# A change to a kernel

A Trainium2 kernel in Tile. Each change is traced through the code before it is run; then its result is given, and at the end why.

## The inputs

From the reference program:

~~~python
D_MODEL = 1024
BATCH = 1
SEQ = 256
DEPTH = 2
N_MIXERS = 2
N_CONV_LAYERS = (DEPTH + N_MIXERS - 1) // N_MIXERS
N_ATTN_LAYERS = DEPTH // N_MIXERS
CONV_WIDTH = 3
N_HEADS = 16
N_KV_HEADS = 4
HEAD_DIM = D_MODEL // N_HEADS
GROUP = N_HEADS // N_KV_HEADS
WINDOW = 128
BLOCK = 128
NEG_INF = -1e30
N_BUCKETS = 32
MAX_DISTANCE = 128
PEER_HEADS = 8
N_KEYS = 128
N_EXPERTS = N_KEYS * N_KEYS
PEER_TOPK = 16
QUERY_DIM = 256
SUB_DIM = QUERY_DIM // 2
PEER_CHUNK = 128
RMS_EPS = 1e-6
kernel_name = "hybrid_conv_swa_peer_encoder"
_drawn_inputs = setup_inputs
def setup_inputs(seed: int = 0) -> dict:
    key = jax.random.key(seed)
    ks = jax.random.split(key, 20)
    D = D_MODEL
    nrm = lambda k, shape, scale: jax.random.normal(k, shape, jnp.float32) * scale
    qkv_cols = (N_HEADS + 2 * N_KV_HEADS) * HEAD_DIM
    return {
        "x": nrm(ks[0], (BATCH, SEQ, D), 1.0),
        "conv_norm_g": 1.0 + nrm(ks[1], (N_CONV_LAYERS, D), 0.02),
        "conv_w_in": nrm(ks[2], (N_CONV_LAYERS, D, 3 * D), D ** -0.5),
        "conv_w": nrm(ks[3], (N_CONV_LAYERS, CONV_WIDTH, D), CONV_WIDTH ** -0.5),
        "conv_w_out": nrm(ks[4], (N_CONV_LAYERS, D, D), D ** -0.5),
        "attn_norm_g": 1.0 + nrm(ks[5], (N_ATTN_LAYERS, D), 0.02),
        "attn_w_qkv": nrm(ks[6], (N_ATTN_LAYERS, D, qkv_cols), D ** -0.5),
        "attn_sink": nrm(ks[7], (N_ATTN_LAYERS, N_HEADS), 0.5),
        "attn_w_o": nrm(ks[8], (N_ATTN_LAYERS, N_HEADS * HEAD_DIM, D), (N_HEADS * HEAD_DIM) ** -0.5),
        "rel_bias": nrm(ks[9], (N_BUCKETS, N_HEADS), 0.1),
        "ffn_norm_g": 1.0 + nrm(ks[10], (DEPTH, D), 0.02),
        "peer_w_q": nrm(ks[11], (DEPTH, D, PEER_HEADS * QUERY_DIM), D ** -0.5),
        "peer_subkeys": nrm(ks[12], (DEPTH, PEER_HEADS, 2, N_KEYS, SUB_DIM), SUB_DIM ** -0.5),
        "peer_u": nrm(ks[13], (DEPTH, N_EXPERTS, D), D ** -0.5),
        "peer_v": nrm(ks[14], (DEPTH, N_EXPERTS, D), D ** -0.5),
        "final_norm_g": 1.0 + nrm(ks[15], (D,), 0.02),
    }
def setup_inputs(seed=0):
    import zlib
    import numpy as np
    out = dict(_drawn_inputs(seed))
    spreads = {}
    factors = {'attn_norm_g': 8.0,
     'attn_sink': 8.0,
     'rel_bias': 7.997,
     'ffn_norm_g': 8.0,
     'peer_w_q': 3.693,
     'peer_subkeys': 3.701,
     'peer_u': 4.061,
     'peer_v': 3.651,
     'final_norm_g': 2.877}
    for name, (base, spread) in spreads.items():
        noise = np.random.default_rng([zlib.crc32(name.encode()), seed]).standard_normal(out[name].shape)
        drawn = base * np.exp(spread * noise) if base else spread * noise
        out[name] = __import__('jax').numpy.asarray(drawn.astype(out[name].dtype))
    for name, factor in factors.items():
        out[name] = (out[name] * factor).astype(out[name].dtype)
    return out
~~~

## The kernel

This version passes the check below. Parts that the changes do not touch are left out, as marked.

~~~python
from collections import deque
from contextlib import ExitStack
import concourse.bass as bass
import concourse.tile as tile
from concourse import mybir
from concourse._compat import with_exitstack
F32 = mybir.dt.float32
F32R = mybir.dt.float32r
BF16 = mybir.dt.bfloat16
I32 = mybir.dt.int32
U32 = mybir.dt.uint32
AF = mybir.ActivationFunctionType
ALU = mybir.AluOpType
AX = mybir.AxisListType
P = 128
T = 256
D = 1024
NT = T // P
KC = D // P
HEADS = 16
HD = 64
TOPK = 16
PH = 8
NSUB = 2 * PH
HALF = 64
EPS = 1e-6
LOW = -3.4e38
NEG = -1e30
SET, SETS, MAIN, LINE, LATE = 32, 4, 160, 16, 64 + 36
FIRST, SPREAD, WARM = 20.0, 2.6, (6, 2, 2, 2, 4, 2)
class Background:
    def __init__(self, tc):
        self.tc = tc
        self.steps = deque()
        self.behind = None
        self.left = self.credit = 0.0
        self.calls = 1
    def plan(self, cost, calls):
        self.left, self.calls, self.credit = cost, calls, 0.0
    def cost(self):
        return sum(step[0] for step in self.steps)
    def add(self, cost, f, *a):
        self.steps.append((cost, f, a))
    def pump(self):
        self.credit += self.left / max(self.calls, 1)
        self.calls -= 1
        while self.steps and (self.credit > 0 or self.steps[0][0] == 0):
            self.step()
        self.credit = min(self.credit, 0.0)
    def step(self):
        cost, f, a = self.steps.popleft()
        self.credit -= cost
        self.left -= cost
        with self.tc.issue_after(self.behind):
            f(*a)
    def drain(self):
        while self.steps:
            self.step()
@with_exitstack
def trunk_kernel(
    ctx: ExitStack,
    tc: tile.TileContext,
    x: bass.AP,
    gains: bass.AP,
    last_gain: bass.AP,
    w_in: bass.AP,
    conv_w: bass.AP,
    w_out: bass.AP,
    w_qk: bass.AP,
    w_v: bass.AP,
    sink: bass.AP,
    w_o: bass.AP,
    relb: bass.AP,
    buckets: bass.AP,
    w_q: bass.AP,
    subk: bass.AP,
    u: bass.AP,
    v: bass.AP,
    out: bass.AP,
):
    nc = tc.nc
    V, S, G, PE = nc.vector, nc.scalar, nc.gpsimd, nc.tensor
    const = ctx.enter_context(tc.tile_pool(name="const", bufs=1))
    big = ctx.enter_context(tc.tile_pool(name="big", bufs=1))
    strm = ctx.enter_context(tc.tile_pool(name="strm", bufs=2))
    ps = ctx.enter_context(tc.tile_pool(name="ps", bufs=2, space=bass.MemoryType.PSUM))
    dram = ctx.enter_context(tc.tile_pool(name="dram", bufs=1, space=bass.MemoryType.DRAM))
    ctx_four = ctx.enter_context(ExitStack())
    bg = Background(tc)
    newest = []
    def matmul(*a, **k):
        newest[:] = [PE.matmul(*a, **k).ins]
        return newest[0]
    def transpose(*a):
        newest[:] = [PE.transpose(*a).ins]
        return newest[0]
    def in_turn():
        return tc.issue_after(newest[0])
    four = []
    def four_banks(pairs):
        if not four or four[1] != pairs:
            ctx_four.close()
            pool = tc.tile_pool(name="pairs" if pairs else "single", bufs=1, space=bass.MemoryType.PSUM)
            four[:] = [ctx_four.enter_context(pool), pairs]
        return four[0]
    def bank(tag, name):
        if tag == "acc":
            return four_banks(False).tile([P, 512], F32, tag=tag, name=name, bufs=4)
        return ps.tile([P, 512], F32, tag=tag, name=name, bufs=2)
    def two_banks(name):
        return four_banks(True).tile([P, 2, 512], F32, tag="pair", name=name, bufs=2)
    xs = const.tile([P, NT, D], F32, name="xs")
    for t in range(NT):
        for h in range(2):
            nc.sync.dma_start(xs[:, t, 512 * h : 512 * h + 512], x[P * t : P * t + P, 512 * h : 512 * h + 512])
    gain = const.tile([P, 4, KC], F32, name="gain")
    nc.scalar.dma_start(gain, gains)
    ident = const.tile([P, P], F32, name="ident")
    iota2 = const.tile([P, P, 2], BF16, name="iota2")
    iota16 = const.tile([P, TOPK, 2], BF16, name="iota16")
    G.iota(ident, pattern=[[1, P]], base=0, channel_multiplier=-1, allow_small_or_imprecise_dtypes=True)
    with tc.issue_after(V.tensor_scalar(ident, ident, 0.0, None, op0=ALU.is_equal).ins):
        V.tensor_scalar(gain, gain, -1.0 / 256.0, None, op0=ALU.mult)
    G.iota(iota16, pattern=[[1, TOPK], [0, 2]], base=0, channel_multiplier=0, allow_small_or_imprecise_dtypes=True)
    G.iota(iota2, pattern=[[1, P], [0, 2]], base=0, channel_multiplier=0, allow_small_or_imprecise_dtypes=True)
    token = const.tile([P, 1], F32, name="token")
    G.iota(token, pattern=[[0, 1]], base=0, channel_multiplier=1, allow_small_or_imprecise_dtypes=True)
    place_in_set = const.tile([P, 1], F32, name="place_in_set")
    for i in range(P // SET):
        G.iota(place_in_set[SET * i : SET * i + SET], pattern=[[0, 1]], base=0, channel_multiplier=1,
               allow_small_or_imprecise_dtypes=True)
    i1T = const.tile([P, P], BF16, name="i1T")
    i2T = const.tile([P, P], BF16, name="i2T")
    gT = const.tile([P, 3, P], BF16, name="gT")
    stat = const.tile([P, 16], F32, name="stat")
    yb = const.tile([P, T], F32, name="yb")
    far = yb[:, : SETS * 2 * SET].rearrange("p (s k) -> p s k", s=SETS)
    eps = const.tile([P, 1], F32, name="eps")
    V.memset(eps, EPS * D)
    blank = const.tile([P, P], F32, name="blank")
    V.memset(blank, 0.0)
    zeros = blank.bitcast(BF16)
    S.activation(stat[:, 10:11], eps, AF.Square)
    roomy = []
    def split_tile(src, spare=False, pieces=1):
        raw = strm.tile([P, D], F32, tag="raw", name="raw", bufs=4)
        hi = strm.tile([P, D], F32R, tag="hi", name="hi", bufs=3)
        if roomy:
            roomy[0] = not roomy[0]
            spare = roomy[0]
        lo = strm.tile([P, D], F32R, tag="oh2" if spare else "lo", name="lo", bufs=2)
        n = D // pieces
        for c in (slice(n * i, n * i + n) for i in range(pieces)):
            nc.sync.dma_start(raw[:, c], src[:, c])
            bg.rounded = (G.tensor_copy if pieces > 1 else S.copy)(hi[:, c], raw[:, c]).ins
            bg.behind = V.tensor_tensor(lo[:, c], raw[:, c], hi[:, c].bitcast(F32), ALU.subtract).ins
        return hi, lo
    def keep_warm(n):
        b = bank("u", "pwarm")
        for _ in range(n):
            matmul(
                b.rearrange("p (a c) -> p a c", a=2), zeros[:, :P], zeros[:, None, :].to_broadcast([P, 2, 256]),
                start=True, stop=True,
            )
    keep_warm(WARM[0])
    order = [w_in[i] for i in range(3 * KC)] + [w_out[i] for i in range(KC)]
    for layer in range(2):
        if layer == 1:
            order += [w_qk[KC], w_qk[KC + 1], w_qk[0], w_v[0], w_v[1]] + [w_qk[c] for c in range(1, 6)]
            order += [w_o[0], w_qk[6], w_o[1], w_qk[7]] + [w_o[c] for c in range(2, KC)]
        order += [w_q[layer, i] for i in range(NSUB)]
        order += [u[layer, i] for i in range(P)] + [v[layer, i] for i in range(P)]
    order = deque(order)
    ahead = deque()
    evicted = []
    def take(n=2):
        prefetch(n)
        return ahead.popleft()
    def prefetch(n, spare=False, pieces=1):
        while order and len(ahead) < n:
            with ExitStack() as held:
                for ins in evicted:
                    held.enter_context(tc.issue_after(ins))
                ahead.append(split_tile(order.popleft(), spare, pieces))
    def cols_product(dst, w, act, nth=None):
        hi, lo = (a.rearrange("p (k c) -> p k c", k=KC) for a in w)
        if nth == 1:
            turns = [(w, k, n) for w, n in ((hi, 0), (hi, 1), (lo, 0)) for k in range(KC)]
        else:
            turns = [(lo, k, 0) for k in range(KC)] + [(hi, k, n) for k in range(KC) for n in range(2)]
        for i, (w, k, n) in enumerate(turns):
            matmul(dst, w[:, k], act[:, k, T * n : T * n + T], start=(i == 0), stop=(i == 3 * KC - 1))
    def opened(dst, w, act):
        hi, lo = (a.rearrange("p (k c) -> p k c", k=KC) for a in w)
        def run(turns, start=False, stop=False):
            for i, (w, k, n) in enumerate(turns):
                with in_turn():
                    matmul(
                        dst, w[:, k], act[:, k, T * n : T * n + T],
                        start=start and i == 0, stop=stop and i == len(turns) - 1,
                    )
        run([(w, k, 0) for k in range(4) for w in (hi, lo)], start=True)
        yield
        run([turn for k in range(4, KC) for turn in ((hi, k - 4, 1), (hi, k, 0), (lo, k, 0))])
        run([(hi, k, 1) for k in range(4, KC)], stop=True)
    chain = []
    def after_chain():
        return tc.issue_after(chain[0]) if chain else ExitStack()
    def narrow(dst, act, nth=1):
        with after_chain():
            cols_product(dst, take(), act, nth)
        chain[:] = newest
    def first_pair(b, act):
        pair = [[a.rearrange("p (k c) -> p k c", k=KC) for a in take(2 - i)] for i in range(2)]
        turns = ((0, 0, 0), (0, 1, 0), (1, 0, 0), (0, 0, 1), (1, 0, 1), (1, 1, 0))
        for n, (i, w, low) in enumerate(turns):
            for k in range(KC):
                with after_chain():
                    chain[:] = [
                        matmul(
                            b[:, i, :T], pair[i][w][:, k], act[:, k, T * low : T * low + T],
                            start=n in (0, 2) and k == 0, stop=n in (3, 5) and k == KC - 1,
                        )
                    ]
    def wide_pair(b, act, between=None):
        pair = [[a.rearrange("p (k c) -> p k c", k=KC) for a in take(2 - i)] for i in range(2)]
        def part(i, low):
            for k in range(KC):
                with after_chain():
                    chain[:] = [
                        matmul(b[:, i, :T], pair[i][1][:, k], act[:, k, :T], start=False, stop=(k == KC - 1))
                        if low else matmul(b[:, i], pair[i][0][:, k], act[:, k], start=(k == 0), stop=False)
                    ]
        part(0, False)
        if between:
            with in_turn():
                between()
        if roomy:
            prefetch(1)
            bg.pump()
        part(1, False)
        if roomy:
            prefetch(2)
        else:
            bg.pump()
        part(0, True)
        prefetch(1)
        part(1, True)
        prefetch(2)
        bg.pump()
    def sum_of_parts(dst, b):
        S.copy(dst, b[:, :, T:])
        V.tensor_tensor(dst, b[:, :, :T], dst, ALU.add)
    def rows_product(acc, w, ah, al, first, between=None):
        hi, lo = w
        cols = [slice(512 * h, 512 * h + 512) for h in range(2)]
        for t in range(NT):
            for h in range(2):
                matmul(acc[t][h], ah[:, P * t : P * t + P], lo[:, cols[h]], start=first, stop=False)
        if between:
            between()
        for t in range(NT):
            for h in range(2):
                matmul(acc[t][h], ah[:, P * t : P * t + P], hi[:, cols[h]], start=False, stop=False)
                matmul(acc[t][h], al[:, P * t : P * t + P], hi[:, cols[h]], start=False, stop=False)
    def last_rows(acc, pairs):
        def one(t, h, c=slice(0, 512), to=None, between=None):
            for n, ((hi, lo), ah, al) in enumerate(pairs):
                for a, b in ((ah, lo), (ah, hi), (al, hi)):
                    if between and n and b is lo:
                        between()
                    ins = matmul(
                        acc[t][h][:, c] if to is None else to, a[:, P * t : P * t + P],
                        b[:, 512 * h + c.start : 512 * h + c.stop],
                        start=to is not None and a is ah and b is pairs[0][0][1],
                        stop=a is al and hi is pairs[-1][0][0],
                    )
            return ins
        return acc, one
    def accumulators(name):
        return [[bank("acc", f"{name}{t}{h}") for h in range(2)] for t in range(NT)]
    def add_to_x(acc, t, h):
        c = slice(512 * h, 512 * h + 512)
        return V.tensor_tensor(xs[:, t, c], acc[t][h], xs[:, t, c], ALU.add).ins
    def room_for_squares():
        return strm.tile([P, 512], BF16, tag="gates", name="squares", bufs=2)
    def squares_of(squares, t, h):
        return S.activation(
            squares, xs[:, t, 512 * h : 512 * h + 512], AF.Square, accum_out=stat[:, 2 * t + h : 2 * t + h + 1]
        ).ins
    def scale(t0, n):
        ss = stat[:, 2 * t0 : 2 * t0 + 2 * n].rearrange("p (t h) -> p t h", h=2)
        m, a, y = (stat[:, i + t0 : i + t0 + n] for i in (4, 6, 8))
        V.scalar_tensor_tensor(m, ss[:, :, 0], eps, ss[:, :, 1], op0=ALU.add, op1=ALU.add)
        V.tensor_scalar(y.bitcast(I32), m.bitcast(I32), -0.5, float(0x5F3759DF), op0=ALU.mult, op1=ALU.add)
        for c in (3.0, 12.0, 768.0):
            if n == 1:
                V.scalar_tensor_tensor(a, y, m, y, op0=ALU.mult, op1=ALU.mult)
            else:
                V.tensor_tensor(a, y, y, ALU.mult)
                V.tensor_tensor(a, a, m, ALU.mult)
            V.scalar_tensor_tensor(y, a, -c, y, op0=ALU.add, op1=ALU.mult)
        return y
    def turned_x(n, xn, last=None, opens=None):
        parts = [(t, h) for t in range(NT) for h in range(2)]
        banks = []
        def turn(i):
            t, h = parts[i]
            banks.append(bank("acc" if t else "g", "ptr").rearrange("p (k c) -> p k c", k=4))
            for j in range(4):
                k = 4 * h + j
                turned = transpose(banks[i][:, j], xs[:, t, P * k : P * k + P], ident)
            for j in range(4):
                k = 4 * h + j
                evicted[:] = [
                    S.activation(xn[:, k, P * t : P * t + P], banks[i][:, j], AF.Copy, scale=gain[:, n, k : k + 1]).ins
                ]
            return turned
        def low(i, j0=0, j1=4):
            t, h = parts[i]
            for j in range(j0, j1):
                k = 4 * h + j
                ins = V.scalar_tensor_tensor(
                    xn[:, k, T + P * t : T + P * t + P], banks[i][:, j], gain[:, n, k : k + 1],
                    xn[:, k, P * t : P * t + P].bitcast(F32), op0=ALU.mult, op1=ALU.subtract,
                ).ins
            return ins
        if last:
            acc, one = last
            one(*parts[0])
            add_to_x(acc, *parts[0])
            one(*parts[1])
            add_to_x(acc, *parts[1])
            prefetch(1, True)
            turn(0)
            one(*parts[2])
            added = add_to_x(acc, *parts[2])
            turn(1)
            with tc.issue_after(added):
                low(0)
            low(1, 0, 2)
            def third():
                with in_turn():
                    turn(2)
            one(*parts[3], between=third)
            added = add_to_x(acc, *parts[3])
            with tc.issue_after(added):
                low(1, 2, 4)
            product = opened(opens, ahead.popleft(), xn)
            next(product)
            with in_turn():
                turn(3)
            low(2)
            low(3)
            for _ in product:
                pass
            prefetch(1)
            evicted[:] = [bg.rounded]
        else:
            for i in range(4):
                with tc.issue_after(turn(i)):
                    keep_warm(WARM[1 + i])
                if i < 2:
                    ins = low(i)
            with tc.issue_after(ins):
                prefetch(1, False, 2)
            with tc.issue_after(bg.behind):
                low(2)
                low(3)
            prefetch(2)
        with tc.issue_after(evicted[0] if last else bg.rounded):
            squares = room_for_squares()
            for part in parts:
                squares_of(squares, *part)
        scale(0, NT)
        return xn
    def factors():
        b = bank("g", "pyb")
        for t in range(NT):
            transpose(b[:, P * t : P * t + P], stat[:, 8 + t : 9 + t].to_broadcast([P, P]), ident)
        S.copy(yb, b[:, :T])
    def times_factor(dst, b, n):
        V.tensor_tensor(
            dst, b if len(b.shape) == 3 else b.rearrange("p (a t) -> p a t", a=n), yb[:, None, :].to_broadcast([P, n, T]), ALU.mult
        )
    class Scratch:
        def __init__(self, tag, name, kb=64):
            self.t = big.tile([P, kb * 256], F32, tag=tag, name=name)
            self.at = 0
        def __call__(self, *shape, dtype=F32):
            n = 1
            for s in shape:
                n *= s
            a = self.t[:, self.at : self.at + n]
            self.at += n
            assert self.at <= self.t.shape[1], self.at
            if dtype != F32:
                a = a.bitcast(dtype)
            names = "abcd"[: len(shape)]
            if len(shape) > 1:
                a = a.rearrange(
                    f"p ({' '.join(names)}) -> p {' '.join(names)}", **dict(zip(names, shape))
                )
            return a
    def conv_mixer(sc):
        cw = sc(KC, 3)
        xn = turned_x(0, big.tile([P, KC, 2 * T], F32R, tag="xa", name="xn"))
        wait_for(nc.gpsimd.dma_start(cw, conv_w).ins, [bg.rounded])
        loaded = load_buckets(sc)
        z = big.tile([P, KC, 2 * T], F32R, tag="HB", name="z")
        ring = [(sc(2, T), sc(T + 2), sc(T)) for _ in range(2)]
        for _, ch, _ in ring:
            V.memset(ch, 0.0)
        def mixed(j, b0, b1):
            cs, ch, y = ring[j % 2]
            if 0 < j < KC - 1:
                sum_of_parts(cs, b0)
                V.tensor_tensor(cs, cs, yb[:, None, :].to_broadcast([P, 2, T]), ALU.mult)
            else:
                times_factor(cs, b0 if j else b0[:, :, :T], 2)
            V.tensor_tensor(ch[:, 1 : T + 1], cs[:, 0], cs[:, 1], ALU.mult)
            V.tensor_scalar(y, ch[:, 0:T], cw[:, j, 0:1], None, op0=ALU.mult)
            V.scalar_tensor_tensor(y, ch[:, 1 : T + 1], cw[:, j, 1:2], y, op0=ALU.mult, op1=ALU.add)
            V.scalar_tensor_tensor(y, ch[:, 2 : T + 2], cw[:, j, 2:3], y, op0=ALU.mult, op1=ALU.add)
            V.tensor_tensor(y, y, yb, ALU.mult)
            V.tensor_tensor(y, b1[:, :T], y, ALU.mult)
            S.copy(z[:, j, :T], y)
            V.tensor_tensor(z[:, j, T:], y, z[:, j, :T].bitcast(F32), ALU.subtract)
        for j in range(KC):
            roomy[:] = [True] if 0 < j < KC - 1 else []
            if j == 2:
                bias_rows(*loaded)
                blank_table()
            if j in (2, 4, 6):
                blank_part(nc.gpsimd, bg.behind)
            wide = 0 < j < KC - 1
            b0, b1 = two_banks("pconv") if j < KC - 1 else bank("u", "pconv"), None
            if wide:
                wide_pair(b0, xn, (lambda: (factors(), mixed(*left))) if j == 1 else None)
            else:
                if j == 0:
                    first_pair(b0, xn)
                else:
                    for i in range(2):
                        narrow(b0[:, T * i : T * i + T], xn, None)
            b1 = bank("g", "pgate")
            narrow(b1[:, :T], xn)
            if j == 0:
                left = j, b0, b1
            else:
                mixed(j, b0, b1)
        acc = accumulators("pout")
        for k in range(KC - 2):
            rows_product(acc, take(), z[:, k, :T], z[:, k, T:], k == 0)
            if k in (0, 3):
                blank_part(nc.gpsimd, bg.behind)
        return last_rows(acc, [(take(KC - k), z[:, k, :T], z[:, k, T:]) for k in (KC - 2, KC - 1)])
    table = dram.tile([P, P * P], F32, name="table")
    cells = table.rearrange("p (f o) -> (p f) o", o=1)
    far_tables = [dram.tile([P, P * SET], F32, name=f"far_table{i}") for i in range(1, SETS)]
    far_cells = [t.rearrange("p (f o) -> (p f) o", o=1) for t in far_tables]
    set_table = dram.tile([P, P * SET], F32, name="set_table")
    set_cells = set_table.rearrange("p (f o) -> (p f) o", o=1)
    ROWS = 2048
    blanked, blanks, group, far_group = [], deque(), ([], [], []), [[] for _ in far_tables]
    def wait_for(ins, others):
        for o in others:
            tc.add_manual_dep(
                ins, o.name, mybir.DependencyInfo(mybir.DependencyClass.Sync, mybir.DependencyReason.DATA),
                reason="transfers of one table in turn",
            )
    def blank_table():
        blanked[:] = [bg.behind]
        blanks.extend(table[:, ROWS * i : ROWS * i + ROWS] for i in range(P * P // ROWS))
    def blank_small_tables():
        assert HALF * SET == ROWS
        blanks.extend(set_table[:, ROWS * i : ROWS * i + ROWS] for i in range(P * SET // ROWS))
        blanks.extend(t[:, HALF * SET : HALF * SET + ROWS] for t in far_tables)
    def blank_part(queue, *behind):
        dst = blanks.popleft().rearrange("p (a c) -> p a c", c=P)
        ins = queue.dma_start(dst, blank[:, None, :].to_broadcast([P, ROWS // P, P])).ins
        wait_for(ins, [*blanked, *behind])
        blanked[:] = [ins]
    def additions(group, columns, to, places, gates, earlier, beside=()):
        new = [] if earlier else group[:]
        for k, c in enumerate(columns):
            def one():
                new.append(
                    nc.gpsimd.indirect_dma_start(
                        to, bass.IndirectOffsetOnAxis(ap=places[:, c : c + 1], axis=0), gates[:, c : c + 1], None,
                        compute_op=ALU.add,
                    ).ins
                )
            if earlier and k < 2:
                one()
                wait_for(new[k], earlier)
            else:
                with tc.issue_after(new[0]):
                    one()
            for g in [*beside, *new[:-1]]:
                tc.declare_no_dep(new[-1], g, reason="other cells")
        group[:] = new
    def far_additions(h, i, k0=0, k1=4, behind=()):
        own = far_group[i]
        additions(
            own, range(4 * h + k0, 4 * h + k1), far_cells[i], far[:, 1 + i, :SET].bitcast(U32), far[:, 1 + i, SET:],
            () if k0 else (own[:] if h else blanked[:]),
        )
        for ins in own[k0:]:
            wait_for(ins, behind)
    def set_additions(h):
        additions(
            group[2], range(4 * h, 4 * h + 4), set_cells, far[:, 0, :SET].bitcast(U32), far[:, 0, SET:],
            group[2][:] if h else blanked[:],
        )
    bias_dram = dram.tile([HEADS, 511], F32, name="bias_dram")
    def load_buckets(sc):
        oh = sc(511)[:33]
        rb, row = sc(HEADS)[:33], sc(511)[:HEADS]
        V.memset(rb[32:33], NEG)
        for to, t in ((rb[0:32], relb), (oh, buckets)):
            wait_for(nc.gpsimd.dma_start(to, t).ins, [bg.rounded])
        return oh, rb, row
    def bias_rows(oh, rb, row):
        b = bank("g", "pbias")
        matmul(b[:HEADS, :511], rb, oh, start=True, stop=True)
        V.tensor_scalar(row, b[:HEADS, 510::-1], -1.0, None, op0=ALU.mult)
        nc.gpsimd.dma_start(bias_dram, row)
    def load_bias(sc, part):
        if part == 0:
            sc.held = sc(HEADS, 384), sc(HEADS)
            nc.scalar.dma_start(sc.held[1], bass.AP(tensor=sink.tensor, offset=sink.offset, ap=[[0, P], [1, HEADS]]))
        h = 2 * part
        nc.scalar.dma_start(
            sc.held[0][:, h : h + 2],
            bass.AP(
                tensor=bias_dram.tensor,
                offset=bias_dram.offset + h * 511,
                ap=[[1, P], [511, 2], [1, 384]],
            ),
        )
    def attention(sc, last):
        bias, sk = sc.held
        qk = sc(10, T)
        vt = sc(NT, T)
        both = big.tile([P, 2, KC, 2 * T], F32R, tag="HB", name="xo")
        bk = bank("u", "pk")
        xn, o = turned_x(2, both[:, 0], last, bk[:, :T]), both[:, 1]
        ring = [(sc(2, 2, T + 1), sc(2, 2, 2, P), sc(2, 2, 2)) for i in range(3)]
        yq = sc(T)
        def all_values(i, bv):
            hi, lo = (a.rearrange("p (k c) -> p k c", k=4) for a in take())
            for t in range(NT):
                for k in range(4):
                    xh = xn[:, 4 * i + k, P * t : P * t + P]
                    xl = xn[:, 4 * i + k, T + P * t : T + P * t + P]
                    matmul(bv[t][:, :T], xh, lo[:, k], start=(i == 0 and k == 0), stop=False)
                    matmul(bv[t][:, :T], xh, hi[:, k], start=False, stop=False)
                    matmul(bv[t][:, :T], xl, hi[:, k], start=False, stop=(i == 1 and k == 3))
        def queries(c):
            b = bank("acc" if 4 <= c < 6 else "g", "pq")
            cols_product(b[:, :T], take(), xn)
            V.tensor_tensor(qk[:, c], b[:, :T], yq, ALU.mult)
        def scores(c):
            p, _, s = ring[c % 3]
            kc = KC + c // 4
            V.tensor_copy(p[:, :, :, T], sk[:, 2 * c : 2 * c + 2, None].to_broadcast([P, 2, NT]))
            b = [bank("u", "psc").rearrange("p (t k) -> p t k", t=2) for i in range(2)]
            for t in range(NT):
                for i in range(2):
                    r = slice(HD * i, HD * i + HD)
                    matmul(b[i][:, t], qk[r, c, P * t : P * t + P], qk[r, kc], start=True, stop=True)
            for t in range(NT):
                for i in range(2):
                    j0 = 383 - P * (1 - t)
                    h = 2 * c + i
                    V.tensor_tensor_reduce(
                        p[:, i, t, :T], b[i][:, t], bias[:, h, j0 : (j0 - T if j0 >= T else None) : -1],
                        1.0, sk[:, h : h + 1], ALU.add, ALU.min, s[:, 0, i, t : t + 1],
                    )
        def softened(c):
            p, _, s = ring[c % 3]
            for t in range(NT):
                for i in range(2):
                    S.activation(
                        p[:, i, t], p[:, i, t], AF.Exp, scale=-1.0, bias=s[:, 0, i, t : t + 1],
                        accum_out=s[:, 1, i, t : t + 1],
                    )
            V.reciprocal(s[:, 1], s[:, 1])
            for t in range(NT):
                V.tensor_scalar(p[:, 0, t], p[:, 0, t], s[:, 1, 0, t : t + 1], None, op0=ALU.mult)
            S.activation(p[:, 1, 0], p[:, 1, 0], AF.Copy, scale=s[:, 1, 1, 0:1])
            V.tensor_scalar(p[:, 1, 1], p[:, 1, 1], s[:, 1, 1, 1:2], None, op0=ALU.mult)
        def turned(c):
            p, pt, _ = ring[c % 3]
            for i in range(2):
                bt = bank("u" if c >= KC - 3 else "g", "ppt").rearrange("p (t k q) -> p t k q", t=2, k=2)
                for t in range(NT):
                    for kt in range(NT):
                        transpose(bt[:, t, kt], p[:, i, t, P * kt : P * kt + P], ident)
                copied[:] = [S.copy(pt[:, i], bt).ins]
        def values(c):
            _, pt, _ = ring[c % 3]
            po = bank("g", "po")
            for t in range(NT):
                for kt in range(NT):
# ... lines 607 to 618 left out
        def project(c, between=None):
            if c == 0:
                acc[:] = accumulators("pwo")
            rows_product(acc, take(), o[:, c, :T], o[:, c, T:], c == 0, between)
        def do(f, c, *a):
            with in_turn():
                f(c, *a)
        cols_product(bk[:, T:], take(), xn, 1)
        b0 = bank("u", "pq")
        with in_turn():
            cols_product(b0[:, :T], take(), xn)
        pair = [bank("acc", f"pv{t}") for t in range(NT)]
        all_values(0, pair)
        with in_turn():
            factors()
        with tc.issue_after(evicted[0]):
            copied[:] = [S.activation(stat[:, 10:11], eps, AF.Exp).ins]
        V.tensor_scalar(yq, yb, -1.0 / 8.0, None, op0=ALU.mult)
        times_factor(qk[:, KC:], bk, 2)
        V.tensor_tensor(qk[:, 0], b0[:, :T], yq, ALU.mult)
        with in_turn():
            all_values(1, pair)
        do(queries, 1)
        for t in range(NT):
            S.activation(vt[:, t], pair[t][:, :T], AF.Copy, scale=stat[:, 8 + t : 9 + t])
        for s in range(KC + 3):
            if s in (0, 2, 4, 6, 8):
# ... lines 646 to 664 left out
    def peer(layer, last, meanwhile):
        sc = Scratch("HB", f"route{layer}")
        sk = sc(NSUB, P)
        with tc.issue_after(blanked[-1]):
            loaded = nc.gpsimd.dma_start(sk, subk[layer]).ins
        bq = bank("u", "pq")
        xr = turned_x(1 + 2 * layer, big.tile([P, KC, 2 * T], F32R, tag="HA", name=f"xr{layer}"), last, bq[:, :T])
        xn = big.tile([P, KC, 2 * T], F32R, tag="xa", name="xn")
# ... lines 673 to 675 left out
        sc.at = 32 * T
# ... lines 677 to 683 left out
        line, col = sc(P, dtype=U32), sc(P, dtype=U32)
# ... lines 685 to 692 left out
        def normed(k):
            w = whole[(k // 2) % 2]
            c = slice(k, k + 2)
            V.tensor_tensor(w, xr[:, c, :T].bitcast(F32), xr[:, c, T:].bitcast(F32), ALU.add)
            V.tensor_tensor(w, w, yb[:, None, :].to_broadcast([P, 2, T]), ALU.mult)
            S.copy(xn[:, c, :T], w)
            V.tensor_tensor(xn[:, c, T:], w, xn[:, c, :T].bitcast(F32), ALU.subtract)
        def best16(vals, idx, src, spare):
            V.max(vals[:, 0:8], src)
            V.max_index(idx[:, 0:8], vals[:, 0:8], src)
            V.match_replace(spare, vals[:, 0:8], src, LOW)
            V.max(vals[:, 8:16], spare)
            V.max_index(idx[:, 8:16], vals[:, 8:16], spare)
        def side(t, c):
            turn[0] += 1
            best16(sv[:, t, c], si[:, t, c], scores[t][:, c], rest[turn[0] % 4])
        def candidates(t, h0, h1):
# ... lines 710 to 713 left out
            V.tensor_tensor(
                to[:, :, 0:2].rearrange("p h r c -> p h (r c)"), b, a[:, :, 0:1].to_broadcast([P, n, TOPK]), ALU.add
            )
            V.tensor_tensor(
                to[:, :, 2:9],
                a[:, :, 1:8, None].to_broadcast([P, n, 7, 8]),
                b[:, :, None, 0:8].to_broadcast([P, n, 7, 8]),
                ALU.add,
            )
            V.tensor_tensor(to[:, :, 9], a[:, :, 8:16], b[:, :, 0:1].to_broadcast([P, n, 8]), ALU.add)
        def pick(t, h):
            best16(tv[:, h], tp[:, h], cand[:, h].rearrange("p r c -> p (r c)"), crest[h % 2])
# ... lines 726 to 739 left out
        def lookup(t, s, h0, h1):
            n, c = TOPK * (h1 - h0), slice(TOPK * h0, TOPK * h1)
            if s == 0:
                V.tensor_copy(
                    sib[:, 2 * h0 : 2 * h1], si[:, t, 2 * h0 : 2 * h1, :, None].to_broadcast([P, 2 * (h1 - h0), TOPK, 2])
                )
            V.tensor_tensor(
                pick16[:, :, c].rearrange("p a (k d) -> p a k d", d=2),
                ab[:, s, None, c].to_broadcast([P, TOPK, n]).rearrange("p a (k d) -> p a k d", d=2),
                iota16[:, :, None, :].to_broadcast([P, TOPK, n // 2, 2]),
                ALU.is_equal,
            )
            ids = sib.rearrange("p (h s) a d -> p s h a d", s=2)[:, s]
            for h in range(h0, h1):
                e = pick16[:, :, TOPK * h : TOPK * h + TOPK].rearrange("p a (k d) -> p a k d", d=2)
                V.tensor_tensor(e, e, ids[:, h, :, None, :].to_broadcast([P, TOPK, TOPK // 2, 2]), ALU.mult)
        def total(t, s, h0, h1):
            c = slice(TOPK * h0, TOPK * h1)
            for n in (8, 4, 2):
                V.tensor_tensor(pick16[:, 0:n, c], pick16[:, 0:n, c], pick16[:, n : 2 * n, c], ALU.add)
            V.tensor_tensor(sel[:, s, c], pick16[:, 0, c], pick16[:, 1, c], ALU.add)
        def gates(t, h0, h1):
            n = h1 - h0
            g = (sel[:, 2] if t else raw_gate).rearrange("p (h k) -> p h k", h=PH)[:, h0:h1]
            v = tv[:, h0:h1]
            V.tensor_tensor(g, v, v[:, :, 0:1].to_broadcast([P, n, TOPK]), ALU.subtract)
            S.activation(g, g, AF.Exp)
            V.tensor_reduce(small[:, 0, h0:h1], g, axis=AX.X, op=ALU.add)
            V.reciprocal(small[:, 1, h0:h1], small[:, 0, h0:h1])
            if t:
                V.tensor_tensor(g, g, small[:, 1, h0:h1, None].to_broadcast([P, n, TOPK]), ALU.mult)
            else:
                for to, at, rows, k in crossed(gate, raw_gate, h0, h1):
                    V.tensor_tensor(to, at, small[rows, 1, h0:h1, None].to_broadcast([at.shape[0], n, k]), ALU.mult)
        def crossed(to, at, h0, h1):
            to, at = (a.rearrange("p (h k) -> p h k", h=PH)[:, h0:h1] for a in (to, at))
            low, high, first, last = slice(0, HALF), slice(HALF, P), slice(0, TOPK // 2), slice(TOPK // 2, TOPK)
            yield to, at, slice(0, P), TOPK
            yield to[high, :, first], at[low, :, last], low, TOPK // 2
            yield to[low, :, last], at[high, :, first], high, TOPK // 2
        def sent(h0, h1):
            c = slice(TOPK * h0, TOPK * h1)
            V.scalar_tensor_tensor(linef[:, c], sel[:, 0, c], float(P), sel[:, 1, c], op0=ALU.mult, op1=ALU.add)
            for to, at, rows, _ in crossed(place, linef, h0, h1):
                V.tensor_scalar(to, at, float(P), token[rows], op0=ALU.mult, op1=ALU.add)
            for h in range(h0, h1):
                for i in range(2):
                    if (h, i) < (6, 1):
                        tile_additions(h, i)
        def tile_additions(h, i, parts=(0, 1), behind=()):
            for part in parts:
                c0 = TOPK * h + TOPK // 4 * (2 * i + part)
                additions(
                    group[i], range(c0, c0 + TOPK // 4), cells, place, gate,
                    () if part else (group[i][:] if h else blanked[:]), group[1 - i],
                )
                for ins in group[i][-4:]:
                    wait_for(ins, behind)
        def in_lanes():
            behind = listed[:]
            for n in range(6):
                set_additions(n)
                tile_additions(*[(6, 1), (7, 0), (7, 1)][n // 2], parts=(n % 2,), behind=behind)
                behind = group[2][:]
        def with_far_sets():
            behind = group[2][:]
            set_additions(6)
            far_additions(0, 0, 0, 2, behind)
            behind = group[2][:]
            set_additions(7)
            far_additions(0, 0, 2, 4, behind)
            far_additions(0, 1, 0, 4, behind)
            landed[:] = group[2]
# ... lines 813 to 815 left out
            def quarters(a):
                return a[:n].rearrange("p (h g k) -> p g h k", g=4, k=4)
# ... lines 818 to 827 left out
        def turned():
            b = bank("g", "psel").rearrange("p (s q) -> p s q", s=4)
            for s in range(3):
                transpose(b[:, s], sel[:, s], ident)
            S.copy(i1T, b[:, 0])
            S.copy(i2T, b[:, 1])
            r = beyond
            V.tensor_copy(gT[:, 0], b[:, 2])
            V.tensor_tensor(r, b[:, 2], gT[:, 0], ALU.subtract)
            V.tensor_copy(gT[:, 1], r)
            V.tensor_tensor(gT[:, 2], r, gT[:, 1], ALU.subtract)
# ... lines 839 to 860 left out
        def compared(c4):
            q = qT[(c4 // 4) % 2]
            for t in range(NT):
                b = bank("g", "psc4").rearrange("p (c n) -> p c n", c=4)
                for c in range(4):
                    matmul(b[:, c], q[:, c, P * t : P * t + P], sk[:, c4 + c], start=True, stop=True)
# ... lines 867 to 873 left out
        for c in range(0, NSUB, 2):
            q = qT[(c // 4) % 2][:, c % 4 : c % 4 + 2]
            b = two_banks("pq") if c else bq
            if c == 2:
                roomy[:] = [True]
# ... lines 879 to 895 left out
        def first_picks():
            compared(NSUB - 4)
            for h0, h1 in ((2, 4), (4, PH)):
                for c in range(2 * h0, 2 * h1):
                    bg.add(1.4, side, 0, c)
                routed(0, h0, h1)
            bg.plan(bg.cost(), HALF // 2 - 4)
        def second_tile():
            for c in range(NSUB):
                bg.add(1.4, side, 1, c)
            routed(1, 0, PH)
        def lines(half, t0):
            return LATE - HALF if half else LINE if t0 < SET else HALF
        def one_hots(half, t0, made):
            oh1 = strm.tile([P, 4, P, 2], BF16, tag="oh1", name="oh1", bufs=2)
            oh2 = strm.tile([P, 4, 4, HALF, 2], BF16, tag="oh2", name="oh2", bufs=2)
            made[t0] = oh1, oh2
            def pairs(a, n):
                return a[:, t0 : t0 + 8].rearrange("p (a t) -> p a t", t=2)[:, :, None, :].to_broadcast([P, 4, n, 2])
            V.tensor_tensor(oh1, iota2[:, None].to_broadcast([P, 4, P, 2]), pairs(i1T, P), ALU.is_equal)
            n = lines(half, t0)
            keys = iota2[:, None, HALF * half : HALF * half + n]
            V.tensor_tensor(oh2[:, 0, :, :n], keys.to_broadcast([P, 4, n, 2]), pairs(i2T, n), ALU.is_equal)
            for j in range(3):
                V.tensor_tensor(oh2[:, 1 + j, :, :n], oh2[:, 0, :, :n], pairs(gT[:, j], n), ALU.mult)
        def spread(half, t0, made):
            hm, (oh1, oh2), n = halves[half], made.pop(t0), lines(half, t0)
            def times(b, c):
                V.tensor_tensor(hm[:, :n, c], b.rearrange("p t i -> p i t"), hm[:, :n, c], ALU.mult)
            if n == HALF:
                b = bank("g", "pg").rearrange("p (t i) -> p t i", t=8)
                for t in range(8):
                    for j in range(3):
# ... lines 929 to 934 left out
            for t1 in range(0, 8, m):
                b = bank("g", "pg")[:, : 3 * m * n].rearrange("p (t j i) -> p t j i", t=m, j=3)
                for t in range(t1, t1 + m):
                    matmul(b[:, t - t1], oh1[:, t // 2, :, t % 2], oh2[:, 1:, t // 2, :n, t % 2], start=True, stop=True)
# ... lines 939 to 941 left out
                else:
                    g = strm.tile([P, m, n], F32, tag="gates", name="sums", bufs=2)
# ... lines 944 to 961 left out
        halves = [
            big.tile([P, HALF, T], F32, tag="HA", name="hm0"),
# ... lines 964 to 966 left out
        def far_pump():
            if far_steps:
                h, i = far_steps.popleft()
                far_additions(h, i, behind=landed if h == 1 and i < 2 else far_group[0] if (h, i) == (0, 2) else ())
        for half, hm in enumerate(halves):
            if half == 1:
                spread_half(0)
                bg.plan(bg.cost(), HALF - 4)
            for j in range(0, HALF, 2):
                if half == 0 and j == HALF - 2:
                    roomy.clear()
                if half == 0 and j == HALF // 2:
                    bg.drain()
                    second_tile()
                    bg.plan(bg.cost(), HALF // 2 + 14)
                wide = half == 0 or j < HALF - 2
                if half == 0 and j == 2:
                    blank_small_tables()
                if half == 0 and j % 4 == 0 and blanks:
                    with tc.issue_after(bg.rounded):
                        blank_part(nc.scalar)
                b = two_banks("ph") if wide else bank("u", "ph")
                if wide:
                    wide_pair(b, xn)
                else:
                    for i in range(2):
                        narrow(b[:, T * i : T * i + T], xn)
                        bg.pump()
                if wide:
                    sum_of_parts(hm[:, j : j + 2], b)
                    S.activation(hm[:, j : j + 2], hm[:, j : j + 2], AF.Gelu)
# ... lines 998 to 1010 left out
        def load_gates(j):
            g = strm.tile([P, 2, MAIN], F32, tag="gates", name="gates", bufs=2)
            def load(t, c, n):
                return nc.scalar.dma_start(g[:, :, c : c + n], t[:, n * j : n * j + 2 * n].rearrange("p (a t) -> p a t", a=2)).ins
# ... lines 1015 to 1028 left out
            if j >= HALF:
                n = 3 if j >= LATE else 2
                f = strm.tile([P, n, 2, SET], F32, tag="oh1" if n == 3 else "far_gates", name="far_gates", bufs=2)
# ... lines 1032 to 1042 left out
        def gated(j, behind):
            for c, g in gates_of.pop(j):
                h = halves[j // HALF][:, j % HALF : j % HALF + 2, c]
                if c.start:
                    h, g = h.rearrange("p a (s t) -> p a s t", t=SET), g.rearrange("p s a t -> p a s t")
                with tc.issue_after(behind):
                    ins = V.tensor_tensor(h, h, g, ALU.mult).ins
            return ins
        def split_pair(j):
            a = aring[:, (j // 2) % 4]
            src = halves[j // HALF][:, j % HALF : j % HALF + 2].rearrange("p a t -> p (a t)")
            copied[:] = [S.copy(a[:, 0], src).ins]
            return V.tensor_tensor(a[:, 1], src, a[:, 0].bitcast(F32), ALU.subtract).ins
        kept, held = (2, 3)[layer], []
# ... lines 1057 to 1063 left out
        for j in range(0, P, 2):
# ... lines 1065 to 1077 left out
            parts = [(a[:, 0, c], a[:, 1, c]) for c in (slice(0, T), slice(T, 2 * T))]
            for i, part in enumerate(parts):
                if j + i >= P - kept:
                    held.append((take(1 + (not held)), *part))
# ... lines 1082 to 1090 left out
    held = []
    def prepare_attention(part):
        if part == 0:
            held.append(Scratch("HA", "mix1"))
        if part < PH:
            load_bias(held[0], part)
        elif part == PH:
            V.tensor_scalar(held[0].held[1], held[0].held[1], -1.0, None, op0=ALU.mult)
# ... lines 1099 to 1101 left out
    def last_row(part):
        if part == 8:
            row = held[0][0]
            with tc.issue_after(bg.behind):
                V.tensor_scalar(row, row, -16.0, None, op0=ALU.mult)
        if part == 0:
            sc = Scratch("HA", "last")
            held.append((sc(D), sc(NT, D)))
            nc.scalar.dma_start(
                held[0][0], bass.AP(tensor=last_gain.tensor, offset=last_gain.offset, ap=[[0, P], [1, D]])
            )
# ... lines 1113 to 1118 left out
    def weighed(t, c):
        return V.tensor_tensor(y[:, t, c], xs[:, t, c], row[:, c], ALU.mult).ins
    def stored(queue, t, c):
        queue.dma_start(out[P * t : P * t + P, c], y[:, t, c])
    def by_scalar_engine(t, c, queue):
        done = S.activation(y[:, t, c], y[:, t, c], AF.Copy, scale=root[:, t : t + 1]).ins
        stored(queue, t, c)
        return done
    def by_vector_engine(t, c, queue):
        V.scalar_tensor_tensor(y[:, t, c], xs[:, t, c], root[:, t : t + 1], row[:, c], op0=ALU.mult, op1=ALU.mult)
        stored(queue, t, c)
    def rooted(t, sums):
        m, r, a = total[:, t : t + 1], root[:, t : t + 1], stat[:, 14 + t : 15 + t]
        root_of[:] = [S.activation(a, sums[-1], AF.Sqrt, bias=part[:, t : t + 1]).ins]
        V.tensor_tensor(m, sums[-1], part[:, t : t + 1], ALU.add)
        V.reciprocal(r, a)
        V.scalar_tensor_tensor(a, r, m, r, op0=ALU.mult, op1=ALU.mult)
        return V.scalar_tensor_tensor(r, a, -3.0, r, op0=ALU.add, op1=ALU.mult).ins
    squares = room_for_squares()
    sums, root_of = [[], []], []
    with tc.issue_after(bg.rounded):
        S.activation(stat[:, 10:11], eps, AF.Sqrt)
    for n, (t, c) in enumerate(ends):
        h = c.start // 512
        if c.start == 768:
            b = bank("u", "pend")[:, :T]
            one(t, h, slice(T, 512), b)
            added = V.tensor_tensor(xs[:, t, c], b, xs[:, t, c], ALU.add).ins
# ... lines 1147 to 1172 left out
def _bucket_rows():
    import numpy as np
    steps = [1, 2, 3, 4, 5, 6, 7, 8, 12, 16, 23, 32, 46, 64, 91]
    rows = np.zeros((33, 511), np.float32)
    for r in range(-255, 256):
        b = sum(abs(r) >= s for s in steps) + (16 if r > 0 else 0)
        rows[b if abs(r) <= 128 else 32, r + 255] = 1.0
    return rows
def _layout(a):
    import numpy as np
    c = np.ascontiguousarray
    def cols(w):
        n = w.shape[1] // P
        return w.reshape(KC, P, n, P).transpose(2, 1, 0, 3).reshape(n, P, D)
    w_in = cols(a["conv_w_in"][0])
# ... lines 1188 to 1215 left out
def kernel(**inputs):
# ... lines 1217 to 1221 left out
    for name, a in _layout({k: _np.asarray(w) for k, w in inputs.items()}).items():
        arrays[f"in_{name}"] = a
        args.append(nc.dram_tensor(f"in_{name}", a.shape, mybir.dt.from_np(a.dtype), kind="ExternalInput").ap())
    out = nc.dram_tensor("out_0", (T, D), F32, kind="ExternalOutput").ap()
# ... lines 1226 to 1230 left out
~~~

## The check

Each version is built for the chip and then run in the instruction-level simulator with its race detector on. The run must end, and the outputs must be finite and agree with the reference within bounds. A version can fail by a data race, a semaphore race, a deadlock, NaN or inf, wrong values, a read of memory that it has not written, or a refusal by the build. The simulator fills memory that was never written with NaN and refuses most reads of bytes that still belong to an earlier tile. Tile gives a tile its slot at its first write; tiles of one tag take their slots in the order in which the code first writes them, while other ready work may be reordered; a deadlock over slots is found when the kernel is built. The race detector takes semaphore waits and drains, with what follows from them, as order. Queue order serves between TensorE's matmuls and transposes, except in the row-tile case below; on another engine it does not order a compute instruction's write after an earlier compute instruction's read, whatever the distance. It also counts as data races, when nothing orders them, two engines on one PSUM bank and 32-partition quadrant, reads included; two matmuls from different row tiles of one tiling mode into one bank and quadrant; and two Pool instructions in which different Q7 cores both read or both write the same 16 partitions, the cores being counted from each operand's start partition. A wait on an engine's compute instruction covers its earlier compute instructions. Most reads of SBUF or PSUM bytes last written under another tensor's name are refused, padding included.

## Change 1, to the kernel above

~~~diff
--- before.py
+++ after.py
@@ -218,7 +218,7 @@
                 with after_chain():
                     chain[:] = [
                         matmul(
-                            b[:, i, :T], pair[i][w][:, k], act[:, k, T * low : T * low + T],
+                            b[i][:, :T], pair[i][w][:, k], act[:, k, T * low : T * low + T],
                             start=n in (0, 2) and k == 0, stop=n in (3, 5) and k == KC - 1,
                         )
                     ]
@@ -381,7 +381,7 @@
         S.copy(yb, b[:, :T])
     def times_factor(dst, b, n):
         V.tensor_tensor(
-            dst, b if len(b.shape) == 3 else b.rearrange("p (a t) -> p a t", a=n), yb[:, None, :].to_broadcast([P, n, T]), ALU.mult
+            dst, b.rearrange("p (a t) -> p a t", a=n), yb[:, None, :].to_broadcast([P, n, T]), ALU.mult
         )
     class Scratch:
         def __init__(self, tag, name, kb=64):
@@ -417,7 +417,8 @@
                 sum_of_parts(cs, b0)
                 V.tensor_tensor(cs, cs, yb[:, None, :].to_broadcast([P, 2, T]), ALU.mult)
             else:
-                times_factor(cs, b0 if j else b0[:, :, :T], 2)
+                for i, b in enumerate([b0] if j else b0):
+                    times_factor(cs if j else cs[:, i : i + 1], b if j else b[:, :T], 2 if j else 1)
             V.tensor_tensor(ch[:, 1 : T + 1], cs[:, 0], cs[:, 1], ALU.mult)
             V.tensor_scalar(y, ch[:, 0:T], cw[:, j, 0:1], None, op0=ALU.mult)
             V.scalar_tensor_tensor(y, ch[:, 1 : T + 1], cw[:, j, 1:2], y, op0=ALU.mult, op1=ALU.add)
@@ -434,11 +435,12 @@
             if j in (2, 4, 6):
                 blank_part(nc.gpsimd, bg.behind)
             wide = 0 < j < KC - 1
-            b0, b1 = two_banks("pconv") if j < KC - 1 else bank("u", "pconv"), None
+            b0, b1 = two_banks("pconv") if wide else bank("u", "pconv"), None
             if wide:
                 wide_pair(b0, xn, (lambda: (factors(), mixed(*left))) if j == 1 else None)
             else:
                 if j == 0:
+                    b0 = b0, bank("u", "pconv")
                     first_pair(b0, xn)
                 else:
                     for i in range(2):
~~~

### Trace

1. The diff, hunk by hunk.
 - `first_pair`: the destination changes from `b[:, i, :T]` (one two-bank tile) to `b[i][:, :T]` (element i of a pair).
 - `times_factor`: the three-dimensional case goes, and the source is always rearranged with `a=n`.
 - `mixed`: for j=0 a loop makes two calls with n=1 on `cs[:, i : i + 1]`. For j=7 there is one call with n=2.
 - `conv_mixer`: j=0 no longer takes tag "pair". It takes `bank("u", "pconv")` twice, and `b0` becomes a tuple.

2. Are the tuple and its indices right? `wide = 0 < j < KC - 1` is False at j=0, so `b0` is a [128,512] tile and `b1` is None. Then `b0 = b0, bank("u", "pconv")` makes two tiles before `first_pair(b0, xn)`. There `b[0][:, :T]` and `b[1][:, :T]` are [128,256], matching the 256 moving columns. At j=1 and j=6 `wide` is True, and `wide_pair` gets the [128,2,512] tile as before. At j=7 `b0` is one "u" tile, indexed `b0[:, T * i : T * i + T]`. The shapes agree.

3. Do the accumulation groups stay right? The turns with i=0 are n=0, 1, 3, with start at n=0, k=0 and stop at n=3, k=7. Those with i=1 are n=2, 4, 5, with start at n=2, k=0 and stop at n=5, k=7. Each tile has its own bank, so the start at n=2 clears bits in bank 1 only, while the group in bank 0 is still open. The Trainium skill's PSUM page confines the clear to the written bank and quadrants. Nothing is lost.

4. Can the "u" slots run out or form a cycle? Tag "u" has two slots. Earlier users are the `pwarm` tiles: `keep_warm(WARM[0])` and four more in `turned_x`. They have only matmul writers and no reader, so each releases after its matmuls. The matmuls of the four in `turned_x` are issued after `turn(i)`, which needs xs, ident and the "g" and "acc" banks, never the new tiles. First writes then run b0[0] at n=0 and b0[1] at n=2. From j=1 to j=6 no "u" tile is requested: `factors`, `pgate` and `bias_rows` use "g". The next request is j=7, long after `mixed(*left)` has read both at j=1. The readers need `yb` from `factors()`, which needs one "g" slot. `pgate` of j=0 holds one, and `pyb` takes the other after the turned x banks are read. Both can be met.

5. Does the move of the pool switch matter? `turned_x` uses "acc" for t=1, so "single" is open. `two_banks` was called at j=0 and is now first called at j=1, where `four[1] != pairs` closes "single" and opens "pairs". The last users of the acc banks are the activations and `low(2)`, `low(3)`, all emitted before j=0. The j=1 matmuls also consume the xn that these write. No tile of "single" is touched afterwards, and `accumulators("pout")` switches back after j=6 as before. No live tile is released early.

6. Are the reads in `mixed` legal and complete? At j=0, `b[:, :T]` rearranged with a=1 is [128,1,256], as are `cs[:, i : i + 1]` and the yb broadcast. Each instruction has one PSUM input and one SBUF input, with fp32 output in SBUF. The trips i=0 and i=1 write both halves of `cs`. The next line reads `cs[:, 0]` and `cs[:, 1]` under the same scratch tile, so Tile orders it. Columns 256 to 511 of the "u" tiles are not read. At j=7 `[b0]` gives one trip with n=2 over 512 columns, as before.

7. Does another caller pass three dimensions to `times_factor`? The printed one, `times_factor(qk[:, KC:], bk, 2)`, passes a [128,512] tile. Any use in the left-out part of `peer` cannot be checked. There `bq` is a two-dimensional "u" tile.

8. Can VectorE collide with TensorE? While `mixed(*left)` reads the two "u" banks at j=1, TensorE writes the "pair" tile and `pgate`, in other banks. Reads of the "u" banks wait for the producing matmuls through Tile, and the j=7 writes wait for release of the slot. A stop flag is not what orders them. No conflict appears.

9. Weighing: no printed line yields a fault. The riskiest new access is the VectorE read of two "u" banks delayed until j=1. It is closed by the absence of "u" requests before j=7 and by `factors()` preceding `mixed(*left)`. The remaining doubt is an unseen three-dimensional caller. The forecast is that the check is passed.

Verdict before the run: it passes the check (chance of passing: 93 in 100).

### Result

The version passed the check.

## Why change 1 passed

A near version deadlocked:

~~~text
DeadlockException: Deadlock detected!
Tile pyb_329 (needed by I-330, InstMatmult from kernel.py::95) is waiting for a slot of tag 'g' of pool 'ps' (bufs=2); all of that tag's slots are held by pconv_224, pgate_273.
Tile hi_436 (needed by I-439, InstTensorCopy from kernel.py::155) is waiting for a slot of tag 'hi' (without tag= or offset=, a tile's tag is its name) of pool 'strm' (bufs=3); all of that tag's slots are held by hi_344, hi_358, hi_422.
Tile raw_536 (needed by I-539, InstDMACopy from kernel.py::154) is waiting for a slot of tag 'raw' (without tag= or offset=, a tile's tag is its name) of pool 'strm' (bufs=4); all of that tag's slots are held by raw_435, raw_449, raw_508, raw_522.
[cut]
~~~

From that version to this one:

~~~diff
--- before.py
+++ after.py
@@ -441,5 +441,5 @@
             else:
                 if j == 0:
-                    b0 = b0, bank("g", "pconv")
+                    b0 = b0, bank("u", "pconv")
                     first_pair(b0, xn)
                 else:
~~~

The change could most easily have broken over the two slots of tag "g". At j=0 both halves of `b0` and the gate product `b1 = bank("g", "pgate")` stay unread until `mixed(*left)` runs at j=1. That call needs `yb`, which `factors()` writes from one more "g" bank: `b = bank("g", "pyb")`.

The line `b0 = b0, bank("u", "pconv")` puts both halves into the two slots of "u". Then `pgate` holds one "g" slot and `pyb` gets the other. The warm-up tiles of "u" need only their matmuls, and no printed line asks for "u" again before j=7.

The near version differs only in `bank("g", "pconv")`. Its message says that `pyb_329` waits while all slots of 'g' are held by `pconv_224` and `pgate_273`. Both would be released by `mixed(*left)`, which reads `yb`, so the wait is a cycle. The waits of `hi_436` and `raw_536` are likely weight tiles queued behind the stopped matmuls. The slot counts come from the code, the wait and its holders from the message, and the dependence on `yb` that closes the cycle from the code. The build found it, so no program reached a chip.

The trace in hindsight. The forecast was right. Step 4 decided it: it counts `pgate` and `pyb` on the two "g" slots, both halves of `b0` on "u", and the next "u" request at j=7. Step 3's turns recount correctly: n=0, 1, 3 for i=0 and n=2, 4, 5 for i=1, with starts at 0 and 2 and stops at 3 and 5.



Step 7 rested on left-out lines; the pass settles its doubt about an unseen three-dimensional caller. Step 9 names the delayed reads of the "u" banks as riskiest, while the near version shows the tight resource to be "g", which step 4 had already counted.

To carry over. When a PSUM tile whose reader is deferred moves to another tag, count every tile of that tag that stays held until that reader has run, plus each one that the deferred reader's own inputs still need, against the tag's `bufs`.
